# A change to a kernel

A Trainium2 kernel in raw Bass. Each change is traced through the code before it is run; then its result is given, and at the end why.

## The inputs

From the reference program:

~~~python
D_MODEL = 1024
BATCH = 1
SEQ = 128
DEPTH = 2
DEC_BATCH = 1
DEC_SEQ = 512
PAST_LEN = 128
GRID_W = 64
N_MIXERS = 2
N_REC_LAYERS = (DEPTH + 1) // 2
N_ATTN_LAYERS = DEPTH // 2
N_MOD = 6
EPS = 1e-6
NEG_INF = -1e30
REC_HEADS = 8
REC_DK = D_MODEL // REC_HEADS
REC_DV = D_MODEL // REC_HEADS
REC_CHUNK = 64
ATTN_HEADS = 16
ATTN_KV_HEADS = 4
ATTN_GROUPS = ATTN_HEADS // ATTN_KV_HEADS
HEAD_DIM = D_MODEL // ATTN_HEADS
WINDOW = 128
ATTN_SCALE = HEAD_DIM ** -0.5
ROPE_BASE = 10000.0
PEER_HEADS = 8
PEER_NKEYS = 128
PEER_EXPERTS = PEER_NKEYS * PEER_NKEYS
PEER_TOPK = 16
PEER_DQ = 256
PEER_DQ_HALF = PEER_DQ // 2
PEER_TOKEN_BLOCK = 128
kernel_name = 'hgrn2_swa_peer_diffusion_step'
_drawn_inputs = setup_inputs
def setup_inputs(seed: int = 0) -> dict:
    key = jax.random.key(seed)
    ks = jax.random.split(key, 23)
    D = D_MODEL
    nrm = lambda k, shape, s: jax.random.normal(k, shape, jnp.float32) * s
    return {
        'x_prompt': nrm(ks[0], (BATCH, SEQ, D), 1.0),
        'x_sample': nrm(ks[1], (DEC_BATCH, DEC_SEQ, D), 1.0),
        'c': nrm(ks[2], (DEC_BATCH, D), 1.0),
        'state_rec': nrm(ks[3], (DEC_BATCH, N_REC_LAYERS, 2, REC_HEADS, REC_DK, REC_DV), 0.5),
        'cache_k': nrm(ks[4], (DEC_BATCH, N_ATTN_LAYERS, PAST_LEN, ATTN_KV_HEADS, HEAD_DIM), 1.0),
        'cache_v': nrm(ks[5], (DEC_BATCH, N_ATTN_LAYERS, PAST_LEN, ATTN_KV_HEADS, HEAD_DIM), 1.0),
        'c_ctx': nrm(ks[6], (D,), 1.0),
        'norm_w': 1.0 + nrm(ks[7], (DEPTH, 2, D), 0.02),
        'ada_w': nrm(ks[8], (DEPTH, D, N_MOD * D), 0.5 * D ** -0.5),
        'ada_b': nrm(ks[9], (DEPTH, N_MOD * D), 0.02),
        'rec_w_in': nrm(ks[10], (N_REC_LAYERS, D, 5 * D), D ** -0.5),
        'rec_lb': nrm(ks[11], (N_REC_LAYERS, 2, REC_HEADS * REC_DK), 0.5),
        'rec_gn_w': 1.0 + nrm(ks[12], (N_REC_LAYERS, REC_DV), 0.02),
        'rec_w_out': nrm(ks[13], (N_REC_LAYERS, D, D), D ** -0.5),
        'attn_w_qkv': nrm(ks[14], (N_ATTN_LAYERS, D, (ATTN_HEADS + 2 * ATTN_KV_HEADS) * HEAD_DIM), D ** -0.5),
        'attn_qn_w': 1.0 + nrm(ks[15], (N_ATTN_LAYERS, HEAD_DIM), 0.02),
        'attn_kn_w': 1.0 + nrm(ks[16], (N_ATTN_LAYERS, HEAD_DIM), 0.02),
        'attn_sink': nrm(ks[17], (N_ATTN_LAYERS, ATTN_HEADS), 1.0),
        'attn_w_out': nrm(ks[18], (N_ATTN_LAYERS, ATTN_HEADS * HEAD_DIM, D), (ATTN_HEADS * HEAD_DIM) ** -0.5),
        'peer_w_q': nrm(ks[19], (DEPTH, D, PEER_HEADS * PEER_DQ), D ** -0.5),
        'peer_keys': nrm(ks[20], (DEPTH, PEER_HEADS, 2, PEER_NKEYS, PEER_DQ_HALF), PEER_DQ_HALF ** -0.5),
        'peer_u': nrm(ks[21], (DEPTH, PEER_EXPERTS, D), D ** -0.5),
        'peer_v': nrm(ks[22], (DEPTH, PEER_EXPERTS, D), PEER_HEADS ** -0.5),
    }
def setup_inputs(seed=0):
    import zlib
    import numpy as np
    out = dict(_drawn_inputs(seed))
    spreads = {}
    factors = {'state_rec': 8.0,
     'cache_k': 3.689,
     'cache_v': 2.963,
     'rec_gn_w': 8.0,
     'attn_qn_w': 8.0,
     'attn_sink': 64.0}
    for name, (base, spread) in spreads.items():
        noise = np.random.default_rng([zlib.crc32(name.encode()), seed]).standard_normal(out[name].shape)
        drawn = base * np.exp(spread * noise) if base else spread * noise
        out[name] = __import__('jax').numpy.asarray(drawn.astype(out[name].dtype))
    for name, factor in factors.items():
        out[name] = (out[name] * factor).astype(out[name].dtype)
    return out
~~~

## The kernel

This version passes the check below. Parts that the changes do not touch are left out, as marked.

~~~python
from contextlib import ExitStack
import numpy as np
import concourse.bass as bass
from concourse import mybir
P = 128
D = 1024
KD = D // P
CTX, LAT = 128, 512
T = CTX + LAT
NT = T // P
NMOD = 6
RH = 8
AH, AKV, HD = 16, 4, 64
HALFT = T // 2
BANK = 512
C0 = BANK - CTX
# ... lines 17 to 19 left out
PH, NK, TK = 8, 128, 16
# ... lines 21 to 26 left out
ACT = mybir.ActivationFunctionType
AX = mybir.AxisListType.X
# ... lines 29 to 77 stand in the diff
        self.nc, self.cst, self.modT, self.which = nc, cst, modT, which
        self.sq, self.hT, self.sum_ps = sq, hT, sum_ps
        self.rstd = ctx.enter_context(nc.sbuf_tensor("rstd" + tag, [P, T], F32))
        self.gain = ctx.enter_context(nc.sbuf_tensor("gain" + tag, [P, KD, 2], F32))
        self.squares = sem("norm_squares")
# ... lines 83 to 120 stand in the diff
        wst = ctx.enter_context(nc.sbuf_tensor("wo_st" + tag, [P, 4, KD, P], F32))
        ps = [ctx.enter_context(nc.psum_tensor(f"wo_ps{s}" + tag, [P, 2 * BANK], F32)) for s in range(2)]
        w_in = [sem(f"wo_in{s}") for s in range(4)]
        w_free, prod, psum_free = sem("wo_free"), sem("wo_prod"), sem("wo_psum_free")
        block = ctx.enter_context(nc.Block())
        @block.sync
        def _(sp):
            for m in range(KD):
                if m >= 4:
                    sp.wait_ge(prod, m - 3)
                sp.dma_start(wst[:, m % 4], w_out[m]).then_inc(w_in[m % 4], 16)
        @block.tensor
        def _(pe):
            for m in range(KD):
                pe.wait_ge(w_in[m % 4], 16 * (m // 4 + 1))
                if m >= 2:
                    pe.wait_ge(psum_free, m - 1)
                for k in range(KD):
                    for tok, col in segments():
                        last = nc.tensor.matmul(ps[m % 2][:, col], wst[:, m % 4, k, :], yT[:, k, tok],
                                                start=(k == 0), stop=(k == KD - 1))
                last.then_inc(prod, 1)
        @block.vector
        def _(dve):
            for m in range(KD):
                dve.wait_ge(prod, m + 1)
                for c, (tok, col) in enumerate(segments()):
                    last = nc.vector.scalar_tensor_tensor(cst.XT[:, m, tok], ps[m % 2][:, col],
                                                          modT[:, 2 * KD + m, c:c + 1], cst.XT[:, m, tok],
                                                          op0=ALU.mult, op1=ALU.add)
                last.then_inc(psum_free, 1)
def rec_mixer(nc, cst, modT, w_in_d, gn_in, masks_in, st_in, st_out, yT):
    Q_, FF_, FB_, G_, V_ = range(5)
    with nc.cleanup_on_exit(), ExitStack() as ctx:
        sb = lambda n, s, d=F32: ctx.enter_context(nc.sbuf_tensor(n, s, d))
        sem = lambda n: nc.alloc_semaphore(n)
        hT = sb("rec_hT", [P, KD, T])
        ms = sb("rec_ms", [P, RH, T])
        wst = sb("rec_wst", [P, 5, KD, P])
# ... lines 160 to 174 left out
        psA = [ctx.enter_context(nc.psum_tensor(f"rec_psA{s}", [P, 2 * BANK], F32)) for s in range(2)]
        psB = [ctx.enter_context(nc.psum_tensor(f"rec_psB{s}", [P, 2 * BANK], F32)) for s in range(2)]
        norm = Norm(nc, ctx, cst, "_rec", modT, 0, yT, hT, psA[0])
# ... lines 178 to 180 left out
        psa_read = sem("rec_psa_read")
# ... lines 182 to 193 left out
        seen = sem("rec_seen")
# ... lines 195 to 197 left out
        block = ctx.enter_context(nc.Block())
        @block.sync
        def _(sp):
            sp.dma_start(masks[:], masks_in).then_inc(small_in, 16)
            sp.dma_start(gn[:], gn_in).then_inc(small_in, 16)
            def head(h, first):
                for n in range(5):
                    if not first:
                        sp.wait_ge(proj, 5 * h + n - 4)
                    sp.dma_start(wst[:, n], w_in_d[h, n]).then_inc(wsem[n], 16)
# ... lines 208 to 220 left out
            store(RH - 1)
            sp.wait_ge(st_sv, 32 * RH)
# ... lines 223 to 230 stand in the diff
                if n == V_:
                    for t in range(NT):
                        for k in range(KD):
                            last = nc.tensor.matmul(ps[:, C0 + P * t:C0 + P * t + P], hT[:, k, P * t:P * t + P],
# ... lines 235 to 240 stand in the diff
                last.then_inc(proj, 1)
            def tiles(n, h, lhs, rhs, which=range(NT)):
                ps = psB[n % 2]
                for t in which:
                    a = slice(P * t, P * t + P)
                    last = nc.tensor.matmul(ps[:, C0 + P * t:C0 + P * t + P], lhs[:, a], rhs[:, a],
                                            start=True, stop=True)
                last.then_inc(full, 1)
            def head(h, s, nxt):
# ... lines 250 to 256 stand in the diff
                    if n == 0:
                        tiles(0, h, ksum, zz["q"])
                        continue
                    d, l = divmod(n - 1, LEVELS)
                    i = (n - 1) % 3
# ... lines 262 to 273 stand in the diff
                for d in range(2):
                    for j in range(4):
                        t = (0 if j == 3 else j + 1) if d == 0 else (0 if j == 3 else 4 - j)
# ... lines 277 to 282 stand in the diff
                for t in range(NT):
                    a, o = slice(P * t, P * t + P), psB[n % 2][:, C0 + P * t:C0 + P * t + P]
# ... lines 285 to 291 left out
                pe.wait_ge(osr, h + 1)
                for tok, col in segments():
# ... lines 294 to 300 stand in the diff
            head(RH - 2, 0, RH - 1)
# ... lines 302 to 309 stand in the diff
                for n in range(5):
                    act.wait_ge(proj, 5 * h + n + 1)
                    src = psA[n % 2][:, C0:C0 + T]
# ... lines 313 to 320 left out
                    act.drain().then_inc(psa_read, 1)
                act.sem_inc(zsem, 1)
            def squares(h):
                act.wait_ge(otr, h + 1)
                nc.scalar.activation(osq[:], oT[:], ACT.Square).then_inc(osr, 1)
# ... lines 326 to 337 left out
        def _(dve):
            norm.dve(dve)
            dve.sem_inc(zfree, 2)
            dve.sem_inc(psb_read, 2)
# ... lines 342 to 382 left out
            def head(h, s, last):
# ... lines 384 to 416 left out
                dve.sem_inc(psb_read, 1)
                dve.sem_inc(st_rdy, 1)
                dve.sem_inc(accr, 1)
# ... lines 420 to 424 left out
                dve.sem_inc(otr, 1)
                dve.sem_inc(psb_read, 1)
                dve.sem_inc(zfree, 1)
# ... lines 428 to 438 left out
            nc.vector.scalar_tensor_tensor(yT[:], yT[:], gn[:, 0:1], ms[:], op0=ALU.mult, op1=ALU.mult)
def peer_scores(nc, cst, modT, wqk, h_hi, h_lo, vals, idxs, tag):
    NS = 2 * PH
    with nc.cleanup_on_exit(), ExitStack() as ctx:
# ... lines 443 to 449 stand in the diff
        v8, i8 = sb("ps_v8", [P, NT, TK]), sb("ps_i8", [P, NT, TK], U32)
# ... lines 451 to 457 stand in the diff
        qfree, sfree = sem("ps_qfree"), sem("ps_sfree")
        seen = sem("ps_seen")
        split = sem("ps_split")
# ... lines 461 to 508 stand in the diff
                    n = 2 * i + s
                    act.wait_ge(qpr, n + 1)
                    nc.scalar.activation(qT[s][:], psA[s][:, C0:C0 + T], ACT.Copy)
                    act.drain()
                    act.sem_inc(qcp, 1)
                    act.sem_inc(qfree, 1)
                    act.wait_ge(spr, n + 1)
                    act.wait_ge(top, n + 1)
                    nc.scalar.activation(sc[s][:].rearrange("p t x -> p (t x)"), psB[s][:, C0:C0 + T], ACT.Copy)
                    act.drain()
                    act.sem_inc(scp, 1)
                    act.sem_inc(sfree, 1)
        @block.vector
        def _(dve):
            norm.dve(dve)
            dve.sem_inc(top, 2)
            dve.wait_ge(split, 1)
            nc.vector.tensor_tensor(h_lo[:], hT[:], h_hi[:], ALU.subtract)
            with dve.Fori(0, NS // 2) as i:
                for s in range(2):
                    n = 2 * i + s
                    dve.wait_ge(scp, n + 1)
                    dve.sem_inc(seen, 1)
# ... lines 532 to 541 left out
                    for t in range(NT):
                        nc.vector.max_index(i8[:, t, 8:16], v8[:, t, 8:16], sc2[:, t, :])
                    dve.drain()
# ... lines 545 to 551 stand in the diff
        sem = lambda n: nc.alloc_semaphore(n + tag)
# ... lines 553 to 557 left out
        eq = [sb(f"sl_eq{s}", [P, W, TK]) for s in range(2)]
# ... lines 559 to 580 stand in the diff
                dve.drain()
                nc.vector.tensor_tensor(cand[:], vt[:, 0:PH, :].unsqueeze(3).to_broadcast([P, PH, TK, TK]),
                                        vt[:, PH:, :].unsqueeze(2).to_broadcast([P, PH, TK, TK]), ALU.add)
# ... lines 584 to 599 left out
                dve.drain().then_inc(ex_in, 1)
# ... lines 601 to 617 left out
                dve.wait_ge(ex_out, t + 1)
# ... lines 619 to 622 left out
                nc.vector.tensor_tensor(row[:, 2, :].rearrange("p (h k) -> p h k", k=TK),
# ... lines 624 to 680 stand in the diff
            def rows(i, s, first):
# ... lines 682 to 688 stand in the diff
            for s in range(2):
                rows(0, s, True)
            with act.Fori(1, NBL // 2) as i:
                for s in range(2):
                    rows(i, s, False)
        @block.sync
        def _(sp):
            with sp.Fori(0, NBL // 2) as i:
                for s in range(2):
                    sp.wait_ge(blk, 2 * i + s + 1)
                    sp.dma_start(gates[:, ds(2 * i + s, 1)].rearrange("p o j t -> p (o j t)"),
                                 gs[s][:].rearrange("p j t -> p (j t)")).then_inc(sv[s], 16)
            for s in range(2):
                sp.wait_ge(sv[s], 16 * (NBL // 2))
def peer_experts(nc, cst, modT, uT, v, gates, h_hi, h_lo, tag):
    J, TB = 4, 32
    NG = NK // J
    with nc.cleanup_on_exit(), ExitStack() as ctx:
        sb = lambda n, s, d=F32: ctx.enter_context(nc.sbuf_tensor(n + tag, s, d))
        sem = lambda n: nc.alloc_semaphore(n + tag)
# ... lines 709 to 730 left out
        block = ctx.enter_context(nc.Block())
# ... lines 732 to 831 left out
        def _(dve):
# ... lines 833 to 853 left out
            def add_up(g, k):
                dve.wait_ge(vp, KD * g + k + 1)
                dst = facc[:, k, :].rearrange("p (a x) -> p a x", a=2)
                nc.vector.tensor_tensor(dst, psV[k % 2][:, :, 0:HALFT], dst, ALU.add).then_inc(vr, 1)
# ... lines 858 to 881 left out
            for k in range(KD):
                for c, tok in ((0, slice(0, CTX)), (1, slice(CTX, T))):
# ... lines 884 to 890 stand in the diff
        with ExitStack() as c1:
            vals = c1.enter_context(nc.sbuf_tensor("vals" + tag, [P, NT, 2 * PH, TK], F32))
# ... lines 893 to 899 stand in the diff
KC0 = 2 * P
KCOLS = 2 * P + LAT
def attn_project(nc, cst, modT, a, zT, ktp, vp):
    NZ = NQ + NKV
    with nc.cleanup_on_exit(), ExitStack() as ctx:
        sb = lambda n, s, d=F32: ctx.enter_context(nc.sbuf_tensor(n, s, d))
        sem = lambda n: nc.alloc_semaphore(n)
        hT = sb("ap_hT", [P, KD, T])
        wst = [sb(f"ap_wst{s}", [P, KD, P]) for s in range(2)]
# ... lines 909 to 914 left out
        gain = sb("ap_gain", [P, NZ])
        vctx = sb("ap_vctx", [P, AKV * HD])
        psA = [ctx.enter_context(nc.psum_tensor(f"ap_psA{s}", [P, 2 * BANK], F32)) for s in range(2)]
        psB = ctx.enter_context(nc.psum_tensor("ap_psB", [P, 2 * BANK], F32))
        psR = [ctx.enter_context(nc.psum_tensor(f"ap_psR{s}", [P, LAT], F32)) for s in range(2)]
        norm = Norm(nc, ctx, cst, "_ap", modT, 0, zT[:, 0:KD, :], hT, psA[0])
        w_in = [sem(f"ap_w_in{s}") for s in range(2)]
# ... lines 922 to 926 left out
        zc = sem("ap_zc")
# ... lines 928 to 937 left out
        block = ctx.enter_context(nc.Block())
        @block.sync
        def _(sp):
            for s in range(2):
                sp.dma_start(wst[s][:], a["wqk_att"][s]).then_inc(w_in[s], 16)
# ... lines 943 to 951 left out
            with sp.Fori(1, NZ // 2) as i:
                for s in range(2):
                    sp.wait_ge(pr, 2 * i + s - 1)
                    sp.dma_start(wst[s][:], a["wqk_att"][2 * i + s]).then_inc(w_in[s], 16)
            sp.wait_ge(outr, 1)
            sp.dma_start(a["new_k"], zT[:, NQ:NZ, 0:CTX]).then_inc(outs, 16)
# ... lines 958 to 960 left out
            sp.wait_ge(cache_in, 64 * NKV)
# ... lines 962 to 976 stand in the diff
                last.then_inc(pr, 1)
            def sums(n, s, first=False):
                pe.wait_ge(zc, n + 3)
# ... lines 980 to 984 left out
            def turned(n, s):
                pe.wait_ge(nz, n + 1)
# ... lines 987 to 999 stand in the diff
            turned(NZ - 2, 0)
            turned(NZ - 1, 1)
            pe.wait_ge(v_in, 16)
            for t in range(NT):
                for k in range(KD):
                    last = nc.tensor.matmul(values(t), hT[:, k, P * t:P * t + P], wv[:, k, :],
                                            start=(k == 0), stop=(k == KD - 1))
# ... lines 1007 to 1014 stand in the diff
                nc.scalar.activation(zT[:, ds(n, 1), :].rearrange("p o t -> p (o t)"), src, ACT.Copy)
                nc.scalar.activation(sqz[s][:], src, ACT.Square)
                act.drain().then_inc(zc, 1)
# ... lines 1018 to 1031 left out
        def _(dve):
# ... lines 1033 to 1036 left out
            dve.sem_inc(ro, 2)
# ... lines 1038 to 1084 left out
    NU = len(units)
# ... lines 1086 to 1091 left out
        sb = lambda n, s, d=F32: ctx.enter_context(nc.sbuf_tensor(n, s, d))
        sem = lambda n: nc.alloc_semaphore(n)
# ... lines 1094 to 1113 left out
        block = ctx.enter_context(nc.Block())
# ... lines 1115 to 1119 left out
        def _(sp):
            sp.dma_start(mask[:], a["win_mask"]).then_inc(c_in, 16)
            sp.dma_start(sink[:], a["sinks"]).then_inc(c_in, 16)
# ... lines 1123 to 1127 left out
                def score(v):
                    c, b, h = units[v]
                    pe.wait_ge(mr, NU * r + v + 1)
                    q, out = qs[c][:, P * b:P * b + P], psS[v % 4]
                    ks = keys(b)
                    if b == 0:
                        last = nc.tensor.matmul(out[:, 0:P], q, ktp[:, p, h, P:2 * P], start=True, stop=True)
                    else:
                        nc.tensor.matmul(out[:, 0:P], q, ktp[:, p, h, 0:P], start=True, stop=True)
                        n = len(ks) - 1
                        last = nc.tensor.matmul(out[:, P:P + n * P], q, ktp[:, p, h, P * ks[1]:P * ks[1] + n * P],
                                                start=True, stop=True)
                    last.then_inc(sf, 1)
# ... lines 1141 to 1237 left out
def program(nc, a, stage):
    with ExitStack() as ctx:
        sb = lambda n, s, d=F32: ctx.enter_context(nc.sbuf_tensor(n, s, d))
        cst = Const()
        cst.XT = sb("XT", [P, KD, T])
        cst.cond = sb("cond", [P, KD, 2])
        cst.ones = sb("ones", [P, P])
        cst.ident = sb("ident", [P, P])
        cst.normw = None
        normw = [sb(f"normw{l}", [P, 2, KD, 2]) for l in range(2)]
        cst.iota = sb("iota", [P, P])
        mods = [sb(f"modT{l}", [P, NMOD * KD, 2]) for l in range(2)]
        with ExitStack() as c1:
# ... lines 1251 to 1254 left out
            def _(sp):
                sp.dma_start(cst.cond[:], a["cond"]).then_inc(ld, 16)
                sp.dma_start(cst.XT[:], a["xT"]).then_inc(ld, 16)
                sp.dma_start(cst.ident[:], a["ident"]).then_inc(ld, 16)
                for l in range(2):
                    sp.dma_start(normw[l][:], a["normw"][l]).then_inc(ld, 16)
                sp.dma_start(cst.iota[:], a["iota"]).then_inc(ld, 16)
                sp.wait_ge(ld, 96)
            @block.scalar
            def _(act):
                act.wait_ge(ld, 96)
                nc.scalar.activation(cst.cond[:], cst.cond[:], ACT.Silu).then_inc(sil, 1)
                act.wait_ge(sil, 1)
            @block.vector
# ... lines 1269 to 1276 stand in the diff
            rec_mixer(nc, cst, mods[0], a["rec_w_in"], a["rec_gn"], a["masks"], a["state"], a["new_state"], yT)
# ... lines 1278 to 1284 stand in the diff
                zT = c1.enter_context(nc.sbuf_tensor("zT", [P, NQ + NKV, T], F32))
                ktp = c1.enter_context(nc.sbuf_tensor("ktp", [P, NKV, 2, KCOLS], F32))
                vp = c1.enter_context(nc.sbuf_tensor("vp", [P, NKV, 2, NT + 1, P], F32))
                attn_project(nc, cst, mods[1], a, zT, ktp, vp)
                yT = c1.enter_context(nc.sbuf_tensor("yTa", [P, KD, T], F32))
# ... lines 1290 to 1292 left out
        with ExitStack() as c1:
# ... lines 1294 to 1296 left out
            def _(sp):
                sp.dma_start(a["yT"], cst.XT[:]).then_inc(sv, 16)
                sp.wait_ge(sv, 16)
# ... lines 1300 to 1309 left out
def attention_constants():
    p, t = np.arange(P), np.arange(LAT)
    nf, grid = HD // 4, 64
    e, part = p % 32, (p % HD) // 32
# ... lines 1314 to 1328 left out
def kernel(**inputs):
# ... lines 1330 to 1332 left out
    L = x["ada_w"].shape[0]
    f = np.ascontiguousarray
    tok = np.concatenate([x["x_prompt"][0], x["x_sample"][0]], 0)
    cond = np.stack([x["c_ctx"], x["c"][0]], -1)
    arr = {
        "xT": f(tok.reshape(T, KD, P).transpose(2, 1, 0)),
# ... lines 1339 to 1345 stand in the diff
        "masks": level_masks(),
        "state": f(x["state_rec"][0, 0]),
        "rec_w_out": f(x["rec_w_out"][0].reshape(KD, P, KD, P).transpose(2, 1, 0, 3)),
    }
    if STAGE >= 2:
        arr["iota"] = f(np.broadcast_to(np.arange(P, dtype=np.float32), (P, P)))
        wq = x["peer_w_q"].reshape(L, KD, P, PH, 2, P).transpose(0, 4, 3, 2, 1, 5)
        keys = x["peer_keys"].transpose(0, 2, 1, 4, 3)[:, :, :, :, None, :]
# ... lines 1354 to 1385 left out
~~~

## The check

Each version is built for the chip and then run in the instruction-level simulator with its race detector on. The run must end, and the outputs must be finite and agree with the reference within bounds. A version can fail by a data race, a semaphore race, a deadlock, NaN or inf, wrong values, a read of memory that it has not written, or a refusal by the build. The simulator fills memory that was never written with NaN and refuses most reads of bytes that still belong to an earlier tile. The race detector takes semaphore waits and drains, with what follows from them, as order. Queue order serves between TensorE's matmuls and transposes, except in the row-tile case below; on another engine it does not order a compute instruction's write after an earlier compute instruction's read, whatever the distance. It also counts as data races, when nothing orders them, two engines on one PSUM bank and 32-partition quadrant, reads included; two matmuls from different row tiles of one tiling mode into one bank and quadrant; and two Pool instructions in which different Q7 cores both read or both write the same 16 partitions, the cores being counted from each operand's start partition. A wait on an engine's compute instruction covers its earlier compute instructions. Most reads of SBUF or PSUM bytes last written under another tensor's name are refused, padding included.

## Change 1, to the kernel above

~~~diff
--- before.py
+++ after.py
@@ -29,49 +29,77 @@
 ds = bass.ds
 def segments():
     return ((slice(0, CTX), slice(C0, BANK)), (slice(CTX, T), slice(BANK, BANK + LAT)))
+class Modulation:
+    PIECES = NMOD * D // 512
+    def __init__(self, nc, ctx, cst, ada_w, adab_in, modT, tag):
+        sb = lambda n, s: ctx.enter_context(nc.sbuf_tensor(n + tag, s, F32))
+        sem = lambda n: nc.alloc_semaphore(n + tag)
+        self.nc, self.cst, self.ada_w, self.adab_in, self.modT = nc, cst, ada_w, adab_in, modT
+        self.wst = [sb(f"ada_wst{s}", [P, KD, 512]) for s in range(2)]
+        self.rows = [sb(f"ada_rows{s}", [2, 512]) for s in range(2)]
+        self.adab = sb("ada_bias", [P, NMOD * KD, 2])
+        self.ps_rows = ctx.enter_context(nc.psum_tensor("ada_psr" + tag, [2, 512], F32))
+        self.ps_cols = ctx.enter_context(nc.psum_tensor("ada_psc" + tag, [P, 4, 2], F32))
+        self.w_in = [sem(f"ada_w_in{s}") for s in range(2)]
+        self.b_in = sem("ada_b_in")
+        self.rowp = sem("ada_rowp")
+        self.rowc = sem("ada_rowc")
+        self.colp = sem("ada_colp")
+        self.colr = sem("ada_colr")
+    def start(self, sp):
+        sp.dma_start(self.adab[:], self.adab_in).then_inc(self.b_in, 16)
+    def sp(self, sp, n, s):
+        sp.wait_ge(self.rowp, n + 1)
+        sp.dma_start(self.wst[s][:], self.ada_w[n]).then_inc(self.w_in[s], 16)
+    def pe(self, pe, rnd, n, s):
+        nc = self.nc
+        pe.wait_ge(self.w_in[s], 16 * rnd + 16)
+        for k in range(KD):
+            last = nc.tensor.matmul(self.ps_rows[:], self.cst.cond[:, k, :], self.wst[s][:, k, :],
+                                    start=(k == 0), stop=(k == KD - 1))
+        last.then_inc(self.rowp, 1)
+        pe.wait_ge(self.rowc, n + 1)
+        pe.wait_ge(self.colr, n + 1)
+        for m in range(4):
+            last = nc.tensor.matmul(self.ps_cols[:, m, :], self.rows[s][:, P * m:P * m + P],
+                                    self.cst.ident[0:2, 0:2], start=True, stop=True)
+        last.then_inc(self.colp, 1)
+    def act(self, act, n, s):
+        act.wait_ge(self.rowp, n + 3)
+        self.nc.scalar.activation(self.rows[s][:], self.ps_rows[:], ACT.Copy).then_inc(self.rowc, 1)
+    def dve(self, dve, n):
+        dve.wait_ge(self.colp, n + 1)
+        at = ds(4 * n, 4)
+        self.nc.vector.tensor_tensor(self.modT[:, at, :], self.ps_cols[:], self.adab[:, at, :],
+                                     ALU.add).then_inc(self.colr, 1)
 def modulation(nc, cst, ada_w, adab_in, modT, tag):
     with nc.cleanup_on_exit(), ExitStack() as ctx:
-        sb = lambda n, s, d=F32: ctx.enter_context(nc.sbuf_tensor(n + tag, s, d))
-        sem = lambda n: nc.alloc_semaphore(n + tag)
-        wst = sb("ada_wst", [P, 2, 4, KD, P])
-        adab = sb("ada_bias", [P, NMOD * KD, 2])
-        ps = [ctx.enter_context(nc.psum_tensor(f"ada_ps{s}" + tag, [P, 4, 2], F32)) for s in range(2)]
-        w_in = [sem(f"ada_w_in{s}") for s in range(2)]
-        w_free = sem("ada_w_free")
-        b_in = sem("ada_b_in")
-        prod = sem("ada_prod")
-        psum_free = sem("ada_psum_free")
+        mod = Modulation(nc, ctx, cst, ada_w, adab_in, modT, tag)
         block = ctx.enter_context(nc.Block())
         @block.sync
         def _(sp):
-            sp.dma_start(adab[:], adab_in).then_inc(b_in, 16)
-            with sp.Fori(0, 6) as i:
+            mod.start(sp)
+            with sp.Fori(0, mod.PIECES // 2) as i:
                 for s in range(2):
-                    sp.wait_ge(w_free, 2 * i + s + 1)
-                    sp.dma_start(wst[:, s], ada_w[2 * i + s]).then_inc(w_in[s], 16)
+                    mod.sp(sp, 2 * i + s, s)
         @block.tensor
         def _(pe):
-            pe.sem_inc(w_free, 2)
-            with pe.Fori(0, 6) as i:
+            pe.sem_inc(mod.rowp, 2)
+            with pe.Fori(0, mod.PIECES // 2) as i:
                 for s in range(2):
-                    pe.wait_ge(w_in[s], 16 * i + 16)
-                    pe.wait_ge(psum_free, 2 * i + s + 1)
-                    for m in range(4):
-                        for k in range(KD):
-                            last = nc.tensor.matmul(ps[s][:, m, :], wst[:, s, m, k, :], cst.cond[:, k, :],
-                                                    start=(k == 0), stop=(k == KD - 1))
-                    last.then_inc(prod, 1)
-                    pe.wait_ge(prod, 2 * i + s + 1)
-                    pe.sem_inc(w_free, 1)
+                    mod.pe(pe, i, 2 * i + s, s)
+        @block.scalar
+        def _(act):
+            with act.Fori(0, mod.PIECES // 2) as i:
+                for s in range(2):
+                    mod.act(act, 2 * i + s, s)
         @block.vector
         def _(dve):
-            dve.sem_inc(psum_free, 2)
-            dve.wait_ge(b_in, 16)
-            with dve.Fori(0, 6) as i:
+            dve.sem_inc(mod.colr, 1)
+            dve.wait_ge(mod.b_in, 16)
+            with dve.Fori(0, mod.PIECES // 2) as i:
                 for s in range(2):
-                    dve.wait_ge(prod, 2 * i + s + 1)
-                    at = ds(8 * i + 4 * s, 4)
-                    nc.vector.tensor_tensor(modT[:, at, :], ps[s][:], adab[:, at, :], ALU.add).then_inc(psum_free, 1)
+                    mod.dve(dve, 2 * i + s)
 class Norm:
     def __init__(self, nc, ctx, cst, tag, modT, which, sq, hT, sum_ps):
         sem = lambda n: nc.alloc_semaphore(n + tag)
@@ -83,38 +111,42 @@
         self.sums = sem("norm_sums")
         self.inv = sem("norm_inv")
         self.root = sem("norm_root")
+        self.scaled = sem("norm_scaled")
         self.ready = sem("norm_ready")
     def act(self, act):
         nc = self.nc
-        nc.scalar.activation(self.sq[:], self.cst.XT[:], ACT.Square).then_inc(self.squares, 1)
+        for k in range(KD):
+            nc.scalar.activation(self.sq[:, k], self.cst.XT[:, k], ACT.Square).then_inc(self.squares, 1)
         act.wait_ge(self.inv, 1)
         nc.scalar.activation(self.rstd[:], self.rstd[:], ACT.Sqrt).then_inc(self.root, 1)
+        shift = self.modT[:, 3 * self.which * KD:3 * self.which * KD + KD, :]
+        for k in range(KD):
+            act.wait_ge(self.scaled, k + 1)
+            for c, tok in ((0, slice(0, CTX)), (1, slice(CTX, T))):
+                nc.scalar.activation(self.hT[:, k, tok], self.hT[:, k, tok], ACT.Identity, bias=shift[:, k, c:c + 1])
+            act.drain().then_inc(self.ready, 1)
     def pe(self, pe):
         nc = self.nc
-        pe.wait_ge(self.squares, 1)
-        for tok, col in segments():
-            for k in range(KD):
+        for k in range(KD):
+            pe.wait_ge(self.squares, k + 1)
+            for tok, col in segments():
                 last = nc.tensor.matmul(self.sum_ps[:, col], self.cst.ones[:], self.sq[:, k, tok],
                                         start=(k == 0), stop=(k == KD - 1))
         last.then_inc(self.sums, 1)
     def dve(self, dve):
-        nc, n0 = self.nc, 3 * self.which * KD
-        shift, scale = self.modT[:, n0:n0 + KD, :], self.modT[:, n0 + KD:n0 + 2 * KD, :]
-        nc.vector.scalar_tensor_tensor(self.gain[:], scale, 1.0, self.cst.normw[:, self.which],
-                                       op0=ALU.add, op1=ALU.mult)
+        nc, n0 = self.nc, (3 * self.which + 1) * KD
+        nc.vector.scalar_tensor_tensor(self.gain[:], self.modT[:, n0:n0 + KD, :], 1.0,
+                                       self.cst.normw[:, self.which], op0=ALU.add, op1=ALU.mult)
         dve.wait_ge(self.sums, 1)
         nc.vector.tensor_scalar(self.rstd[:], self.sum_ps[:, C0:C0 + T], 1.0 / D, EPS, ALU.mult, ALU.add)
         dve.drain()
         nc.vector.reciprocal(self.rstd[:], self.rstd[:]).then_inc(self.inv, 1)
         dve.wait_ge(self.root, 1)
-        nc.vector.tensor_tensor(self.hT[:], self.cst.XT[:],
-                                self.rstd[:].unsqueeze(1).to_broadcast([P, KD, T]), ALU.mult)
-        dve.drain()
         for k in range(KD):
             for c, tok in ((0, slice(0, CTX)), (1, slice(CTX, T))):
-                last = nc.vector.tensor_scalar(self.hT[:, k, tok], self.hT[:, k, tok], self.gain[:, k, c:c + 1],
-                                               shift[:, k, c:c + 1], ALU.mult, ALU.add)
-        dve.drain().then_inc(self.ready, 1)
+                nc.vector.scalar_tensor_tensor(self.hT[:, k, tok], self.cst.XT[:, k, tok], self.gain[:, k, c:c + 1],
+                                               self.rstd[:, tok], op0=ALU.mult, op1=ALU.mult)
+            dve.drain().then_inc(self.scaled, 1)
 def out_projection(nc, cst, w_out, yT, modT, tag):
     with nc.cleanup_on_exit(), ExitStack() as ctx:
         sem = lambda n: nc.alloc_semaphore(n + tag)
@@ -223,8 +255,7 @@
         @block.tensor
         def _(pe):
             norm.pe(pe)
-            pe.wait_ge(norm.ready, 1)
-            def project(h, n):
+            def project(h, n, first=False):
                 pe.wait_ge(wsem[n], 16 * h + 16)
                 pe.wait_ge(psa_read, 5 * h + max(n, 1))
                 ps = psA[n % 2]
@@ -235,6 +266,8 @@
                                                     wst[:, n, k, :], start=(k == 0), stop=(k == KD - 1))
                 else:
                     for k in range(KD):
+                        if first:
+                            pe.wait_ge(norm.ready, k + 1)
                         for tok, col in segments():
                             last = nc.tensor.matmul(ps[:, col], wst[:, n, k, :], hT[:, k, tok],
                                                     start=(k == 0), stop=(k == KD - 1))
@@ -250,7 +283,7 @@
                 zz = z[s]
                 todo = [0, 1, 2, 3, 4] if nxt is not None else []
                 for n in range(15):
-                    if n % 3 == 0 and todo:
+                    if n in (4, 9) and todo:
                         project(nxt, todo.pop(0))
                     pe.wait_ge(psb_read, NB * h + n + 1)
                     pe.wait_ge(lvl, 15 * h + n + 1)
@@ -262,12 +295,16 @@
                     tiles(n, h, zz[f"k{d}"] if l == 0 else kl[i], ql[i])
                 for d in range(2):
                     n = TR0 + d
+                    if d == 1 and todo:
+                        project(nxt, todo.pop(0))
                     pe.wait_ge(psb_read, NB * h + n + 1)
                     pe.wait_ge(accr, 3 * h + d + 1)
                     for t in range(NT):
                         last = nc.tensor.transpose(psB[n % 2][:, C0 + P * t:C0 + P * t + P],
                                                    kf[d][:, P * t:P * t + P], cst.ident[:])
                     last.then_inc(full, 1)
+                if todo:
+                    project(nxt, todo.pop(0))
                 n = UU
                 pe.wait_ge(psb_read, NB * h + n + 1)
                 pe.wait_ge(ktr, 2 * h + 2)
@@ -277,6 +314,8 @@
                         last = nc.tensor.matmul(psB[n % 2][:, BANK * d + P * j:BANK * d + P * j + P],
                                                 kt[d][:, t, :], zz["v"][:, P * t:P * t + P], start=True, stop=True)
                 last.then_inc(full, 1)
+                if todo:
+                    project(nxt, todo.pop(0))
                 n = OO
                 pe.wait_ge(psb_read, NB * h + n + 1)
                 pe.wait_ge(accr, 3 * h + 3)
@@ -294,7 +333,7 @@
                     last = nc.tensor.matmul(psB[n % 2][:, col], cst.ones[:], osq[:, tok], start=True, stop=True)
                 last.then_inc(full, 1)
             for n in range(5):
-                project(0, n)
+                project(0, n, n == 0)
             with pe.Fori(0, RH // 2 - 1) as i:
                 head(2 * i, 0, 2 * i + 1)
                 head(2 * i + 1, 1, 2 * i + 2)
@@ -302,8 +341,8 @@
             head(RH - 1, 1, None)
         @block.scalar
         def _(act):
+            act.sem_inc(psa_read, 1)
             norm.act(act)
-            act.sem_inc(psa_read, 1)
             def evacuate(h, s):
                 zz = z[s]
                 act.wait_ge(zfree, h + 1)
@@ -443,7 +482,7 @@
         sb = lambda n, s, d=F32: ctx.enter_context(nc.sbuf_tensor(n + tag, s, d))
         sem = lambda n: nc.alloc_semaphore(n + tag)
         hT, sq = sb("ps_hT", [P, KD, T]), sb("ps_sq", [P, KD, T])
-        wst = [sb(f"ps_wst{s}", [P, KD + 1, P]) for s in range(2)]
+        wst = [sb(f"ps_wst{s}", [P, KD + 1, P]) for s in range(4)]
         qT = [sb(f"ps_qT{s}", [P, T]) for s in range(2)]
         sc = [sb(f"ps_sc{s}", [P, NT, P]) for s in range(2)]
         sc2 = sb("ps_sc2", [P, NT, P])
@@ -451,7 +490,7 @@
         psA = [ctx.enter_context(nc.psum_tensor(f"ps_psA{s}" + tag, [P, 2 * BANK], F32)) for s in range(2)]
         psB = [ctx.enter_context(nc.psum_tensor(f"ps_psB{s}" + tag, [P, 2 * BANK], F32)) for s in range(2)]
         norm = Norm(nc, ctx, cst, "_ps" + tag, modT, 1, sq, hT, psA[0])
-        w_in = [sem(f"ps_w_in{s}") for s in range(2)]
+        w_in = [sem(f"ps_w_in{s}") for s in range(4)]
         qpr, qcp = sem("ps_qpr"), sem("ps_qcp")
         spr, scp = sem("ps_spr"), sem("ps_scp")
         top = sem("ps_top")
@@ -461,48 +500,48 @@
         block = ctx.enter_context(nc.Block())
         @block.sync
         def _(sp):
-            for s in range(2):
+            for s in range(4):
                 sp.dma_start(wst[s][:], wqk[s]).then_inc(w_in[s], 16)
-            with sp.Fori(1, NS // 2) as i:
-                for s in range(2):
-                    sp.wait_ge(spr, 2 * i + s - 1)
-                    sp.dma_start(wst[s][:], wqk[2 * i + s]).then_inc(w_in[s], 16)
+            with sp.Fori(1, NS // 4) as i:
+                for s in range(4):
+                    sp.wait_ge(spr, 4 * i + s - 3)
+                    sp.dma_start(wst[s][:], wqk[4 * i + s]).then_inc(w_in[s], 16)
         @block.tensor
         def _(pe):
             norm.pe(pe)
-            pe.wait_ge(norm.ready, 1)
-            def query(i, s):
-                n = 2 * i + s
+            def query(i, s, first=False):
+                n = 4 * i + s
                 pe.wait_ge(w_in[s], 16 * i + 16)
                 pe.wait_ge(qfree, n + 1)
                 for k in range(KD):
+                    if first:
+                        pe.wait_ge(norm.ready, k + 1)
                     for tok, col in segments():
-                        last = nc.tensor.matmul(psA[s][:, col], wst[s][:, k, :], hT[:, k, tok],
+                        last = nc.tensor.matmul(psA[s % 2][:, col], wst[s][:, k, :], hT[:, k, tok],
                                                 start=(k == 0), stop=(k == KD - 1))
                 last.then_inc(qpr, 1)
             def score(i, s):
-                n = 2 * i + s
+                n = 4 * i + s
                 pe.wait_ge(qcp, n + 1)
                 pe.wait_ge(sfree, n + 1)
                 for t in range(NT):
-                    last = nc.tensor.matmul(psB[s][:, C0 + P * t:C0 + P * t + P], qT[s][:, P * t:P * t + P],
+                    last = nc.tensor.matmul(psB[s % 2][:, C0 + P * t:C0 + P * t + P], qT[s % 2][:, P * t:P * t + P],
                                             wst[s][:, KD, :], start=True, stop=True)
                 last.then_inc(spr, 1)
-            query(0, 0)
-            query(0, 1)
-            with pe.Fori(0, NS // 2 - 1) as i:
-                score(i, 0)
-                query(i + 1, 0)
-                score(i, 1)
-                query(i + 1, 1)
-            score(NS // 2 - 1, 0)
-            score(NS // 2 - 1, 1)
+            query(0, 0, True)
+            with pe.Fori(0, NS // 4 - 1) as i:
+                for s in range(4):
+                    query(i + (s + 1) // 4, (s + 1) % 4)
+                    score(i, s)
+            for s in range(4):
+                if s < 3:
+                    query(NS // 4 - 1, s + 1)
+                score(NS // 4 - 1, s)
         @block.scalar
         def _(act):
-            norm.act(act)
             act.sem_inc(qfree, 2)
             act.sem_inc(sfree, 2)
-            act.wait_ge(norm.ready, 1)
+            norm.act(act)
             nc.scalar.activation(h_hi[:], hT[:], ACT.Copy).then_inc(split, 1)
             with act.Fori(0, NS // 2) as i:
                 for s in range(2):
@@ -545,7 +584,7 @@
                     nc.vector.tensor_copy(vals[:, :, ds(n, 1), :].rearrange("p t a k -> p t (a k)"), v8[:])
                     nc.vector.tensor_copy(idxs[:, :, ds(n, 1), :].rearrange("p t a k -> p t (a k)"), i8[:])
                     dve.drain()
-def peer_select(nc, cst, vals, idxs, picks, tag):
+def peer_select(nc, cst, vals, idxs, picks, tag, ada=None):
     W = PH * TK
     with nc.cleanup_on_exit(), ExitStack() as ctx:
         sb = lambda n, s, d=F32: ctx.enter_context(nc.sbuf_tensor(n + tag, s, d))
@@ -559,22 +598,51 @@
         row = sb("sl_row", [P, 3, W])
         den = sb("sl_den", [P, PH])
         ps = ctx.enter_context(nc.psum_tensor("sl_ps" + tag, [P, 3, W], F32))
-        ex_in, ex_out, rows, trs, seen = (sem(n) for n in ("sl_ex_in", "sl_ex_out", "sl_rows", "sl_trs", "sl_seen"))
+        ex_in, ex_out = sem("sl_ex_in"), sem("sl_ex_out")
+        rows = sem("sl_rows")
+        trs = sem("sl_trs")
+        seen = sem("sl_seen")
+        mod = Modulation(nc, ctx, cst, *ada, tag) if ada else None
         block = ctx.enter_context(nc.Block())
+        if mod:
+            @block.sync
+            def _(sp):
+                mod.start(sp)
+                with sp.Fori(0, mod.PIECES // 2) as i:
+                    for s in range(2):
+                        mod.sp(sp, 2 * i + s, s)
         @block.scalar
         def _(act):
+            if mod:
+                for s in range(2):
+                    mod.act(act, s, s)
             with act.Fori(0, NT) as t:
+                if mod:
+                    for s in range(2):
+                        mod.act(act, 2 * t + 2 + s, s)
                 act.wait_ge(ex_in, t + 1)
                 nc.scalar.activation(row[:, 2, :], row[:, 2, :], ACT.Exp).then_inc(ex_out, 1)
         @block.tensor
         def _(pe):
+            if mod:
+                pe.sem_inc(mod.rowp, 2)
+                for s in range(2):
+                    mod.pe(pe, 0, s, s)
             with pe.Fori(0, NT) as t:
+                if mod:
+                    for s in range(2):
+                        mod.pe(pe, t + 1, 2 * t + 2 + s, s)
                 pe.wait_ge(rows, t + 1)
                 for j in range(3):
                     last = nc.tensor.transpose(ps[:, j, :], row[:, j, :], cst.ident[:])
                 last.then_inc(trs, 1)
         @block.vector
         def _(dve):
+            if mod:
+                dve.sem_inc(mod.colr, 1)
+                dve.wait_ge(mod.b_in, 16)
+                mod.dve(dve, 0)
+                mod.dve(dve, 1)
             with dve.Fori(0, NT) as t:
                 nc.vector.tensor_copy(vt[:], vals[:, ds(t, 1)].rearrange("p o a k -> p (o a) k"))
                 nc.vector.tensor_copy(it[:], idxs[:, ds(t, 1)].rearrange("p o a k -> p (o a) k"))
@@ -624,57 +692,67 @@
                                         row[:, 2, :].rearrange("p (h k) -> p h k", k=TK),
                                         den[:].unsqueeze(2).to_broadcast([P, PH, TK]), ALU.mult)
                 dve.drain().then_inc(rows, 1)
+                if mod:
+                    mod.dve(dve, 2 * t + 2)
+                    mod.dve(dve, 2 * t + 3)
                 dve.wait_ge(trs, t + 1)
                 dve.sem_inc(seen, 1)
                 nc.vector.tensor_copy(picks[:, :, ds(P * t, P)], ps[:])
                 dve.drain()
 def peer_gates(nc, cst, picks, gates, tag):
-    TB = 32
-    RING = 4
+    TB, TU, TI = 32, 16, 8
+    NBL, NU = T // TB, T // TU
     with nc.cleanup_on_exit(), ExitStack() as ctx:
-        sb = lambda n, s, d=F32: ctx.enter_context(nc.sbuf_tensor(n + tag, s, d))
+        sb = lambda n, s, d=BF16: ctx.enter_context(nc.sbuf_tensor(n + tag, s, d))
         sem = lambda n: nc.alloc_semaphore(n + tag)
-        pk = [sb(f"gt_pk{s}", [P, 3, TB]) for s in range(2)]
-        oh1 = [sb(f"gt_oh1{r}", [P, 4, NK]) for r in range(RING)]
-        oh2 = [sb(f"gt_oh2{r}", [P, 4, NK]) for r in range(RING)]
-        gs = [sb(f"gt_gs{s}", [P, NK, TB]) for s in range(2)]
-        ps = [ctx.enter_context(nc.psum_tensor(f"gt_ps{q}" + tag, [P, 8, NK], F32)) for q in range(4)]
+        keyrow = sb("gt_keyrow", [P, NK, TI])
+        pk = sb("gt_pk", [P, 4, T])
+        oh1 = [sb(f"gt_oh1{r}", [P, TU // TI, NK, TI]) for r in range(2)]
+        oh2 = sb("gt_oh2", [P, TU // TI, NK, TI])
+        ohh = [sb(f"gt_ohh{r}", [P, TU // TI, NK, TI]) for r in range(2)]
+        ohl = [sb(f"gt_ohl{r}", [P, TU // TI, NK, TI]) for r in range(2)]
+        gs = [sb(f"gt_gs{s}", [P, NK, TB], F32) for s in range(2)]
+        ps = [ctx.enter_context(nc.psum_tensor(f"gt_ps{q}" + tag, [P, TI, NK], F32)) for q in range(4)]
         oh = sem("gt_oh")
         mm = sem("gt_mm")
         ev = sem("gt_ev")
         blk = sem("gt_blk")
         sv = [sem(f"gt_sv{s}") for s in range(2)]
         block = ctx.enter_context(nc.Block())
-        NBL = T // TB
         @block.vector
         def _(dve):
-            with dve.Fori(0, NBL // 2) as i:
-                for s in range(2):
-                    nc.vector.tensor_copy(pk[s][:], picks[:, :, ds(2 * TB * i + TB * s, TB)])
+            nc.vector.tensor_copy(keyrow[:], cst.iota[:].unsqueeze(2).to_broadcast([P, NK, TI]))
+            nc.vector.tensor_copy(pk[:, 0:3], picks[:])
+            dve.drain()
+            nc.vector.tensor_tensor(pk[:, 3], picks[:, 2], pk[:, 2], ALU.subtract)
+            dve.drain()
+            keys = keyrow[:].unsqueeze(1).to_broadcast([P, TU // TI, NK, TI])
+            with dve.Fori(0, NU // 2) as i:
+                for r in range(2):
+                    n = 2 * i + r
+                    part = [pk[:, j, ds(2 * TU * i + TU * r, TU)].rearrange("p (g x) -> p g x", x=TI).unsqueeze(2)
+                            .to_broadcast([P, TU // TI, NK, TI]) for j in range(4)]
+                    nc.vector.tensor_tensor(oh2[:], part[1], keys, ALU.is_equal)
+                    dve.wait_ge(mm, n + 1)
+                    nc.vector.tensor_tensor(oh1[r][:], part[0], keys, ALU.is_equal)
                     dve.drain()
-                    for q in range(TB // 4):
-                        r = q % RING
-                        dve.wait_ge(mm, 8 * (2 * i + s) + q + 1)
-                        for x in range(4):
-                            t = 4 * q + x
-                            nc.vector.tensor_scalar(oh1[r][:, x, :], cst.iota[:], pk[s][:, 0, t:t + 1], None, ALU.is_equal)
-                            nc.vector.tensor_scalar(oh2[r][:, x, :], cst.iota[:], pk[s][:, 1, t:t + 1],
-                                                    pk[s][:, 2, t:t + 1], ALU.is_equal, ALU.mult)
-                        dve.drain().then_inc(oh, 1)
+                    nc.vector.tensor_tensor(ohh[r][:], oh2[:], part[2], ALU.mult)
+                    nc.vector.tensor_tensor(ohl[r][:], oh2[:], part[3], ALU.mult)
+                    dve.drain().then_inc(oh, 1)
         @block.tensor
         def _(pe):
-            pe.sem_inc(mm, RING)
-            with pe.Fori(0, NBL // 2) as i:
-                for s in range(2):
-                    for q in range(TB // 4):
-                        n = 8 * (2 * i + s) + q
-                        pe.wait_ge(oh, n + 1)
-                        if q % 2 == 0:
-                            pe.wait_ge(ev, 4 * (2 * i + s) + q // 2 + 1)
-                        for x in range(4):
-                            last = nc.tensor.matmul(ps[q // 2][:, 4 * (q % 2) + x, :], oh1[q % RING][:, x, :],
-                                                    oh2[q % RING][:, x, :], start=True, stop=True)
-                        last.then_inc(mm, 1)
+            pe.sem_inc(mm, 2)
+            with pe.Fori(0, NU // 2) as i:
+                for r in range(2):
+                    n = 2 * i + r
+                    pe.wait_ge(oh, n + 1)
+                    for g in range(TU // TI):
+                        pe.wait_ge(ev, 2 * n + g + 1)
+                        for x in range(TI):
+                            o = ps[2 * r + g][:, x, :]
+                            nc.tensor.matmul(o, oh1[r][:, g, :, x], ohh[r][:, g, :, x], start=True, stop=False)
+                            last = nc.tensor.matmul(o, oh1[r][:, g, :, x], ohl[r][:, g, :, x], start=False, stop=True)
+                    last.then_inc(mm, 1)
         @block.scalar
         def _(act):
             act.sem_inc(ev, 4)
@@ -682,7 +760,8 @@
                 if not first:
                     act.wait_ge(sv[s], 16 * i)
                 for q in range(4):
-                    act.wait_ge(mm, 8 * (2 * i + s) + 2 * q + 2 + RING)
+                    if q % 2 == 0:
+                        act.wait_ge(mm, 2 * (2 * i + s) + q // 2 + 3)
                     nc.scalar.activation(gs[s][:, :, 8 * q:8 * q + 8].rearrange("p j t -> p t j"), ps[q][:],
                                          ACT.Copy).then_inc(ev, 1)
                 act.drain().then_inc(blk, 1)
@@ -884,7 +963,7 @@
                     nc.vector.scalar_tensor_tensor(cst.XT[:, k, tok], facc[:, k, tok], modT[:, 5 * KD + k, c:c + 1],
                                                    cst.XT[:, k, tok], op0=ALU.mult, op1=ALU.add)
             dve.drain()
-def peer(nc, cst, modT, wqk, uT, v, gates, tag):
+def peer(nc, cst, modT, wqk, uT, v, gates, tag, ada=None):
     with ExitStack() as ctx:
         h_hi = ctx.enter_context(nc.sbuf_tensor("h_hi" + tag, [P, KD, T], BF16))
         h_lo = ctx.enter_context(nc.sbuf_tensor("h_lo" + tag, [P, KD, T], BF16))
@@ -893,7 +972,7 @@
             idxs = c1.enter_context(nc.sbuf_tensor("idxs" + tag, [P, NT, 2 * PH, TK], F32))
             picks = c1.enter_context(nc.sbuf_tensor("picks" + tag, [P, 3, T], F32))
             peer_scores(nc, cst, modT, wqk, h_hi, h_lo, vals, idxs, tag)
-            peer_select(nc, cst, vals, idxs, picks, tag)
+            peer_select(nc, cst, vals, idxs, picks, tag, ada)
             peer_gates(nc, cst, picks, gates, tag)
         peer_experts(nc, cst, modT, uT, v, gates, h_hi, h_lo, tag)
 NQ, NKV = AH * HD // P, AKV * HD // P
@@ -962,15 +1041,14 @@
         @block.tensor
         def _(pe):
             norm.pe(pe)
-            pe.wait_ge(norm.ready, 1)
             pe.wait_ge(c_in, 80)
-            def project(n, s):
-                rnd = n // 2 if isinstance(n, int) else None
-                pe.wait_ge(w_in[s], 16 * rnd + 16)
-                proj_rest(n, s)
-            def proj_rest(n, s):
+            def project(i, s, first=False):
+                n = 2 * i + s
+                pe.wait_ge(w_in[s], 16 * i + 16)
                 pe.wait_ge(zc, n + 1)
                 for k in range(KD):
+                    if first:
+                        pe.wait_ge(norm.ready, k + 1)
                     for tok, col in segments():
                         last = nc.tensor.matmul(psA[s][:, col], wst[s][:, k, :], hT[:, k, tok],
                                                 start=(k == 0), stop=(k == KD - 1))
@@ -987,13 +1065,12 @@
                 pe.wait_ge(ro, n + 1)
                 nc.tensor.matmul(psR[s][:], rot[:], zT[:, ds(n, 1), CTX:T].rearrange("p o t -> p (o t)"),
                                  start=True, stop=True).then_inc(tn, 1)
-            project(0, 0)
-            project(1, 1)
+            project(0, 0, True)
+            project(0, 1)
             sums(0, 0, True)
             with pe.Fori(1, NZ // 2) as i:
                 for s in range(2):
-                    pe.wait_ge(w_in[s], 16 * i + 16)
-                    proj_rest(2 * i + s, s)
+                    project(i, s)
                     sums(2 * i + s - 1, 1 - s)
                     turned(2 * i + s - 2, s)
             sums(NZ - 1, 1)
@@ -1007,8 +1084,8 @@
             last.then_inc(vpr, 1)
         @block.scalar
         def _(act):
+            act.sem_inc(zc, 2)
             norm.act(act)
-            act.sem_inc(zc, 2)
             def take(n, s):
                 act.wait_ge(pr, n + 1)
                 src = psA[s][:, C0:C0 + T]
@@ -1269,8 +1346,7 @@
             def _(dve):
                 nc.vector.memset(cst.ones[:], 1.0)
                 dve.drain()
-        for l in range(2 if stage > 2 else 1):
-            modulation(nc, cst, a["ada_w"][l], a["ada_b"][l], mods[l], f"_{l}")
+        modulation(nc, cst, a["ada_w"][0], a["ada_b"][0], mods[0], "_0")
         cst.normw = normw[0]
         with ExitStack() as c1:
             yT = c1.enter_context(nc.sbuf_tensor("yT", [P, KD, T], F32))
@@ -1278,7 +1354,8 @@
             out_projection(nc, cst, a["rec_w_out"], yT, mods[0], "_rec")
         if stage >= 2:
             gates = nc.dram_tensor("gates", [P, T // 32, NK, 32], F32, kind="Internal").ap()
-            peer(nc, cst, mods[0], a["wqk"][0], a["uT"][0], a["v"][0], gates, "_p0")
+            peer(nc, cst, mods[0], a["wqk"][0], a["uT"][0], a["v"][0], gates, "_p0",
+                 (a["ada_w"][1], a["ada_b"][1], mods[1]))
         if stage >= 3:
             cst.normw = normw[1]
             with ExitStack() as c1:
@@ -1339,7 +1416,7 @@
         "cond": f(cond.reshape(KD, P, 2).transpose(1, 0, 2)),
         "ident": np.eye(P, dtype=np.float32),
         "normw": f(np.repeat(x["norm_w"].reshape(L, 2, KD, P).transpose(0, 3, 1, 2)[..., None], 2, -1)),
-        "ada_w": f(x["ada_w"].reshape(L, KD, P, 12, 4, P).transpose(0, 3, 2, 4, 1, 5)),
+        "ada_w": f(x["ada_w"].reshape(L, KD, P, 12, 512).transpose(0, 3, 2, 1, 4)),
         "ada_b": f(np.repeat(x["ada_b"].reshape(L, NMOD * KD, P).transpose(0, 2, 1)[..., None], 2, -1)),
         "rec_w_in": f(x["rec_w_in"][0].reshape(KD, P, 5, RH, P)[:, :, [0, 1, 2, 4, 3]].transpose(3, 2, 1, 0, 4)),
         "rec_gn": f(x["rec_gn_w"].reshape(P, 1)),
~~~

### Trace

1. Hunks in order.
- `Modulation`: `wst` 2×[P,8,512], `rows` 2×[2,512], `ps_rows`, `ps_cols`; semaphores `w_in`, `b_in`, `rowp`, `rowc`, `colp`, `colr`.
- `Norm`: squares per k, gain and rstd on DVE, shift on ACT; `scaled` is new and `ready` now counts to 8.
- `rec_mixer`: `project` waits per k on its first call, five projections move to new places, `psa_read` is raised earlier.
- `peer_scores`: `wst` ring of 4, new query/score order, early `qfree`/`sfree`.
- `peer_select`: optional modulation of layer 1.
- `peer_gates`: bf16 one-hots, hi/lo split, 16-token units.
- `attn_project`: `project(i, s)`, early `zc`.
- `program` and host: layer 1 modulation moved, `ada_w` relaid.

2. Modulation layout. The host gives [12, P, KD, 512] with input index k*128+p, the layout of `cond[:, k, :]`. Rows become [2,512]. The K=2 product with `ident[0:2, 0:2]` places output 512n+128m+p at `modT[p, 4n+m, c]`. This matches `ds(4 * n, 4)`. Matmuls are fp32 with 512 output columns, exactly one bank. Legal and right.

3. Does the single `ps_rows` race? Piece 0: `rowp` starts at 2, the product makes it 3, ACT waits 0+3, copies, and raises `rowc` to 1. PE waits `rowc >= 1` before its column products, so piece 1 overwrites only after the copy. `rows[s]` is rewritten in piece n+2 after `rowp >= n+5`, a product issued after piece n's column products; a wait covers earlier PE instructions. `ps_cols`: `colr` starts at 1 and piece n needs n+1, so DVE has read n-1. `wst[s]`: SP at n=2 waits `rowp >= 3`, piece 0 finished; at n=11 it waits 12, piece 9 finished. All four reuses are covered.

4. Do the small PSUM tensors share a bank? The old `ada_ps0` and `ada_ps1`, 32 bytes each, were written by PE and read by DVE concurrently in code that passes a bank-conflict check, so tensors sit in separate banks. Three banks in `peer_select` is far under eight.

5. Norm. PE waits `squares >= k+1`; both segments use different banks, so the interleaved groups do not clear each other's bits. `rstd` follows `sums`, and a drain covers the earlier `gain` write. DVE writes `hT[:, k]` as XT*gain*rstd, drains, raises `scaled`; ACT waits k+1, adds `shift[:, k, c:c+1]`, drains, raises `ready`. The formula equals the old one. The Trainium skill's ScalarE page gives func(scale*in+bias) with a [128,1] bias operand, so the Identity bias form is legal. The `gain` and `shift` offsets, (3*which+1)*KD and 3*which*KD, are as before.

6. The first projection overwrites `psA[0]`, which holds the sums. With `psa_read` raised early, is anything left in the way? `pe.wait_ge(norm.ready, k + 1)` at k=0 follows `scaled`, which follows DVE's drained read of `sum_ps`. The same holds for `query(0, 0, True)` and `project(0, 0, True)`. Later projections follow ready=8 in PE's program. The first writes to `psA[1]` touch fresh bytes.

7. Removed `act.wait_ge(norm.ready, 1)` before `h_hi`: ACT now writes `hT` itself and drains after every k, so the copy is ordered. DVE's `h_lo` waits `split`, after that copy. Closed.

8. `rec_mixer` placement. Five pops: n=4, n=9, d==1, before UU, before OO. All five run before PE waits `osr`. Projection 2 of the next head needs ACT to evacuate 0, which needs `zfree` h+2; that is 2 plus h finished heads, already there. Is there a cycle through DVE if it asks for the next head's `zsem` before its UU work? Lines 384 to 416 and SP's 208 to 220 are left out, so this cannot be settled; the printed counts show no cycle.

9. `peer_scores` order: q0, then q1 s0 q2 s1 q3 s2 q4 s3, ending s15. q2 needs `qfree` 3, given by ACT's copy of q0; s1 needs `qcp` 2, after ACT evacuates s0. q3 needs 4, from that copy of q1. No cycle. `qT[0]` is rewritten for n=2 after `spr >= 2`, which covers score 0. `wst[s]` reload at i=1 waits s+1, the score that last used it; at i=3, s=3 it waits 12, score 11. The tail gives q13, s12, q14, s13, q15, s14, s15. Good.

10. `peer_select` interleave. Pieces 0, 1, then 2t+2 and 2t+3 for t=0..4: twelve, with rounds 0 and t+1. Deadlock? At t=0, PE's piece 2 columns need `colr` 3, given by pieces 0 and 1. Piece 3's row product needs no `colr`, so ACT completes piece 3 and reaches `ex_in`. DVE gets `ex_out`, raises `rows`, then does piece 2, giving `colr` 4, which piece 3's columns need. PE then takes the `rows` wait. At t=4 the pieces are 10 and 11, and the same chain holds. DVE's added writes touch only `modT`. `cond` and `ident` persist.

11. `peer_gates` values. Keys 0..127 are exact in bf16; `pk[:, 3]` is gate minus its bf16 value, so hi+lo keeps about 16 bits. Each x runs a start=True product directly followed by start=False on the same columns. The Trainium skill's PSUM page says a first matmul clears the bank's bits, but not the data, so earlier columns survive and no open group is broken.

12. Hazards there. `oh2` is overwritten after the previous unit's drain; `oh1[r]`, `ohh[r]`, `ohl[r]` after `mm >= n+1`: n=2 needs 3, unit 0 finished; n=39 needs 40, unit 37. Multiplies come after a drain on `oh2`. `ev` starts at 4 and use u=2n+g waits u+1: u=4 waits 5, ps[0] evacuated. ACT for block b waits 2b+q//2+3, the unit count plus 2; block 19 ends at 42 = 2+40. Token 16n+8g+x lands in `gs` column 8q+x. Operands have three free dims, the shape that `cand` already uses. PSUM is 4×2 banks, exactly eight.

13. `attn_project`: `project(0, 1)` waits `w_in[1]` 16, n=1, `zc` 2, all as before. `zT` as `sq` is overwritten only after `pr`, behind the sums.

14. Weighing: no printed access is unordered, no value changes, and SBUF growth (36 KiB in select, 9 KiB in scores) is modest. The riskiest new access is the first projection into `psA[0]`, closed by the `ready` wait at k=0. The residue is the unseen DVE/SP order in `rec_mixer`, a possible deadlock. The forecast is a pass.

Verdict before the run: it passes the check (chance of passing: 81 in 100).

### Result

The version passed the check.

## Why change 1 passed

A near version deadlocked:

~~~text
DeadlockException: Deadlock detected!
simulate(): machine quiescent with 28 timeline(s) still parked — deadlock:
  Core 0: PE waits for DVE, DVE waits for PE.
  The program has branches, so an instruction said to be still to come may never run.
  Core 0: PE is stuck at I-3677 (Matmult, kernel.py:64): ada_colr_p0 (Sem113) is 3 and must be >= 4. DVE I-3701 (TensorTensor, kernel.py:73) adds 1 on each pass of its loop, and DVE is stuck in that loop at I-3807; 3 more instructions would a
~~~

From that version to this one:

~~~diff
--- before.py
+++ after.py
@@ -642,8 +642,7 @@
                 dve.sem_inc(mod.colr, 1)
                 dve.wait_ge(mod.b_in, 16)
+                mod.dve(dve, 0)
+                mod.dve(dve, 1)
             with dve.Fori(0, NT) as t:
-                if mod:
-                    mod.dve(dve, 2 * t)
-                    mod.dve(dve, 2 * t + 1)
                 nc.vector.tensor_copy(vt[:], vals[:, ds(t, 1)].rearrange("p o a k -> p (o a) k"))
                 nc.vector.tensor_copy(it[:], idxs[:, ds(t, 1)].rearrange("p o a k -> p (o a) k"))
@@ -694,11 +693,11 @@
                                         den[:].unsqueeze(2).to_broadcast([P, PH, TK]), ALU.mult)
                 dve.drain().then_inc(rows, 1)
+                if mod:
+                    mod.dve(dve, 2 * t + 2)
+                    mod.dve(dve, 2 * t + 3)
                 dve.wait_ge(trs, t + 1)
                 dve.sem_inc(seen, 1)
                 nc.vector.tensor_copy(picks[:, :, ds(P * t, P)], ps[:])
                 dve.drain()
-            if mod:
-                mod.dve(dve, 2 * NT)
-                mod.dve(dve, 2 * NT + 1)
 def peer_gates(nc, cst, picks, gates, tag):
     TB, TU, TI = 32, 16, 8
~~~

The place most easily broken is the layer-1 modulation threaded through `peer_select`. In trip t, PE runs pieces 2t+2 and 2t+3 before `pe.wait_ge(rows, t + 1)` and the transposes that raise `trs`. Each piece's column products first wait `pe.wait_ge(self.colr, n + 1)`, which the DVE adds must supply.

`colr` starts at 1. DVE runs pieces 0 and 1 ahead of its loop, giving 3, enough for piece 2. Piece 3 needs 4, so DVE must add piece 2 before it blocks on the transposes. `mod.dve(dve, 2 * t + 2)` and `mod.dve(dve, 2 * t + 3)`, placed after the drain that raises `rows` and before `dve.wait_ge(trs, t + 1)`, do that.

The near version added piece 2 only at the start of trip 1, beyond trip 0's `trs` wait. PE stopped at piece 3 with "ada_colr_p0 (Sem113) is 3 and must be >= 4", before the transposes DVE was waiting for. The message gives I-3807 only as where DVE is stuck in its loop; that this is the `trs` wait is likely.

The deciding rule comes from the code and the message: a wait must not precede, on its own engine, the work that the other engine needs in order to meet it.

The trace in hindsight. The forecast was right. Step 10 decided it: it counted `colr` to 3 after pieces 0 and 1, to 4 after piece 2, and placed piece 2's add right after `rows` is raised, ahead of PE's `rows` wait; the near run confirms that dependence. One remark is false: step 14's "no value changes", because step 11 itself finds that hi+lo keeps only about 16 bits of each gate; the pass shows that the outputs stay within the check's bounds. Step 14 ranked another access as riskiest, though step 10's ordering was the fragile one, and its space remark left out `peer_gates`, which grows by about 18 KiB (16.75 KiB to 35 KiB beside the unchanged `gs` buffers). Step 4 inferred separate banks from earlier code, and step 8 left a possible deadlock open on left-out lines. The pass settles both for this check; it shows nothing about the chip.

To carry over. When a piecewise pipeline is threaded into another loop, write each engine's order for one trip and check that every wait's increments come before the point where the supplying engine blocks on the waiter.
